# A change to a kernel

A Trainium2 kernel in raw Bass. Each change is traced through the code before it is run; then its result is given, and at the end why.

## The inputs

From the reference program:

~~~python
D_MODEL = 1024
BATCH = 1
SEQ = 512
DEPTH = 1
HEAD_DIM = 64
ATTN_SCALE = HEAD_DIM ** -0.5
QBLK = 128
A_HEADS = 8
A_LATENT = 128
IDX_HEADS = 8
IDX_DIM = 64
IDX_SCALE = (IDX_HEADS * IDX_DIM) ** -0.5
TOPK_MAX = 256
B_HEADS = 4
C_GROUPS = ((128, 1), (512, 4), (2048, 16))
C_HEADS_PER_GROUP = 4
C_HEADS = C_HEADS_PER_GROUP * len(C_GROUPS)
N_BUCKETS = 32
MAX_DISTANCE = 2048
N_BIAS_HEADS = A_HEADS + B_HEADS + C_HEADS
D_FF = -(-8 * D_MODEL // (3 * 256)) * 256
N_BRANCH = 3
IN_SPLITS = (A_HEADS * HEAD_DIM, A_LATENT, IDX_HEADS * IDX_DIM, IDX_DIM, IDX_HEADS,
             B_HEADS * 2 * HEAD_DIM, B_HEADS * 2 * HEAD_DIM, B_HEADS * 2 * HEAD_DIM,
             C_HEADS * HEAD_DIM, C_HEADS * HEAD_DIM, C_HEADS * HEAD_DIM,
             D_MODEL, D_MODEL, D_MODEL)
IN_WIDTH = sum(IN_SPLITS)
EPS = 1e-6
kernel_name = 'hybrid_dsa_diff_dilated_gated_block'
_drawn_inputs = setup_inputs
def setup_inputs(seed: int = 0) -> dict:
    key = jax.random.key(seed)
    ks = jax.random.split(key, 24)
    f32 = jnp.float32
    nrm = lambda k, shape, s: jax.random.normal(k, shape, f32) * s
    gain = lambda k, shape: 1.0 + 0.02 * jax.random.normal(k, shape, f32)
    L, D = DEPTH, D_MODEL
    return {
        'x': nrm(ks[0], (BATCH, SEQ, D), 1.0),
        'c': nrm(ks[1], (BATCH, D), 1.0),
        'w_ada': nrm(ks[2], (L, D, 6 * D), D ** -0.5),
        'b_ada': nrm(ks[3], (L, 6 * D), 0.02),
        'g_norm1': gain(ks[4], (L, D)),
        'w_in': nrm(ks[5], (L, D, IN_WIDTH), D ** -0.5),
        'w_uk': nrm(ks[6], (L, A_HEADS, HEAD_DIM, A_LATENT), HEAD_DIM ** -0.5),
        'w_uv': nrm(ks[7], (L, A_HEADS, A_LATENT, HEAD_DIM), A_LATENT ** -0.5),
        'g_kv': gain(ks[8], (L, A_LATENT)),
        'lam_q1': nrm(ks[9], (L, HEAD_DIM), 0.1),
        'lam_k1': nrm(ks[10], (L, HEAD_DIM), 0.1),
        'lam_q2': nrm(ks[11], (L, HEAD_DIM), 0.1),
        'lam_k2': nrm(ks[12], (L, HEAD_DIM), 0.1),
        'g_subln': gain(ks[13], (L, 2 * HEAD_DIM)),
        'w_branch_a': nrm(ks[14], (L, A_HEADS * HEAD_DIM, D), (A_HEADS * HEAD_DIM) ** -0.5),
        'w_branch_b': nrm(ks[15], (L, B_HEADS * 2 * HEAD_DIM, D), (B_HEADS * 2 * HEAD_DIM) ** -0.5),
        'w_branch_c': nrm(ks[16], (L, C_HEADS_PER_GROUP * HEAD_DIM, D), (C_HEADS_PER_GROUP * HEAD_DIM) ** -0.5),
        'w_out': nrm(ks[17], (L, D, D), D ** -0.5),
        'g_norm2': gain(ks[18], (L, D)),
        'w_gate_up': nrm(ks[19], (L, D, 2 * D_FF), D ** -0.5),
        'w_down': nrm(ks[20], (L, D_FF, D), D_FF ** -0.5),
        'rel_bias': nrm(ks[21], (N_BUCKETS, N_BIAS_HEADS), 0.5),
        'g_final': gain(ks[22], (D,)),
    }
def setup_inputs(seed=0):
    import zlib
    import numpy as np
    out = dict(_drawn_inputs(seed))
    spreads = {}
    factors = {'g_norm1': 4.097,
     'g_kv': 8.0,
     'lam_q1': 22.987,
     'lam_k1': 34.566,
     'lam_k2': 40.128,
     'g_subln': 28.778,
     'g_norm2': 4.641,
     'g_final': 8.138,
     'lam_q2': 8.0}
    for name, (base, spread) in spreads.items():
        noise = np.random.default_rng([zlib.crc32(name.encode()), seed]).standard_normal(out[name].shape)
        drawn = base * np.exp(spread * noise) if base else spread * noise
        out[name] = __import__('jax').numpy.asarray(drawn.astype(out[name].dtype))
    for name, factor in factors.items():
        out[name] = (out[name] * factor).astype(out[name].dtype)
    return out
~~~

## The kernel

This version passes the check below. Parts that the changes do not touch are left out, as marked.

~~~python
from contextlib import ExitStack
import concourse.bass as bass
from concourse import mybir
F32 = mybir.dt.float32
F32R = mybir.dt.float32r
ALU = mybir.AluOpType
ACT = mybir.ActivationFunctionType
P = 128
D = 1024
S = 512
KT = D // P
NBLK = S // P
DH = 64
A_H, B_H, C_H = 8, 4, 4
DFF = 2816
FT = DFF // P
CW = 256
TOPK = 128
EPS = 1e-6
# ... lines 20 to 25 left out
COL_AQ, COL_AKV, COL_IQ, COL_IKW = 0, 512, 640, 1152
# ... lines 27 to 37 left out
TL_A, TL_CQK, TL_CV, TL_ATT = 0, 14, 26, 30
# ... lines 39 to 92 left out
        if dense_at(v) is not None and 0 in dense_at(v)[1]:
# ... lines 94 to 110 left out
TL_DN = TL_GU + 44
# ... lines 112 to 115 left out
def hybrid_block(nc, a, out):
    ctx = ExitStack()
    def place(name, at_kb, shape, dt=F32):
        return nc.alloc_sbuf_tensor_at(name, shape, dt, offset=16512 + int(at_kb * 1024))
    def sem(name):
        return ctx.enter_context(nc.semaphore(name))
    with ctx:
        h_hi = place("h_hi", 0, [P, KT, S], F32R)
        h_lo = place("h_lo", 16, [P, KT, S], F32R)
        w_raw = [place(f"w_raw{s}", 32 + 8 * s, [P, KT, CW]) for s in range(2)]
        w_hi = [place(f"w_hi{s}", 48 + 8 * s, [P, KT, CW], F32R) for s in range(2)]
        w_lo = [place(f"w_lo{s}", 64 + 8 * s, [P, KT, CW], F32R) for s in range(2)]
        ident = place("ident", 80, [P, P])
        ones = place("ones", 80.5, [P, P])
        gkv = place("gkv", 81, [P, P])
        cst = place("cst", 81.5, [P, 768])
        R = 84.5
        x_nat = place("x_nat", R + 33, [P, NBLK, D])
        junk = [place(f"junk{b}", R + 49 + 4 * b, [P, D]) for b in range(2)]
        prow = place("prow", R + 57, [P, P])
        onehot = place("onehot", R + 58, [33, ROW_W])
        relb = place("relb", R + 64.5, [33, 24])
        brow = place("brow", R + 65, [24, ROW_W])
# ... lines 139 to 147 stand in the diff
        score = place("score", R + 12, [P, 1152])
        iq_split = place("iq_split", R + 103, [P, 8, S], F32R)
        ik_hi = place("ik_hi", R + 17, [P, S], F32R)
        ik_lo = place("ik_lo", R + 19, [P, S], F32R)
        iw_T = place("iw_T", R + 27, [P, S])
        relu_t = [place(f"relu_t{b}", R + at, [P, S]) for b, at in enumerate((21, 23, 29, 31))]
# ... lines 154 to 212 left out
        b_ada, g_n1, g_n2, g_fin, c_col, g_sub = (pcol[:, 0:48], pcol[:, 48:56], pcol[:, 56:64], pcol[:, 64:72],
                                                  pcol[:, 72:80], pcol[:, 80:81])
        c_exp, c_act, mod, amp1, amp2 = col(8), col(8), col(48), col(8), col(8)
        shift1, scale1, gate1, shift2, scale2, gate2 = (mod[:, 8 * j:8 * j + 8] for j in range(6))
        g_sub_s = col(1)
        ms_x, rs_x, ms_kv, rs_kv, ms_n, rs_n = (col(4) for _ in range(6))
# ... lines 219 to 225 left out
            return ctx.enter_context(nc.psum_tensor(name, [P, S], F32))
        tile_ps = [bank("tile_ps0"), bank("tile_ps1")]
        s_ps = [bank("s_ps0"), bank("s_ps1")]
# ... lines 229 to 234 stand in the diff
        w_loaded = [sem("w_loaded0"), sem("w_loaded1")]
        w_hi_made = [sem("w_hi_made0"), sem("w_hi_made1")]
        w_split = [sem("w_split0"), sem("w_split1")]
        tile_made = [sem("tile_made0"), sem("tile_made1")]
        tile_out = [sem("tile_out0"), sem("tile_out1")]
        vec_in = sem("vec_in")
# ... lines 241 to 247 stand in the diff
        ada3_in = [sem(f"ada3_in{j}") for j in range(4)]
        ada3_added = sem("ada3_added")
# ... lines 250 to 255 stand in the diff
        wc_in = sem("wc_in")
        pe0 = sem("pe0")
        brow_out = sem("brow_out")
# ... lines 259 to 268 left out
        x_sq = sem("x_sq")
        pow_in = sem("pow_in")
        pow_out = sem("pow_out")
        x_scaled = sem("x_scaled")
        xt_made = sem("xt_made")
        xt_read = sem("xt_read")
        h_full_made = sem("h_full_made")
        h_hi_made = sem("h_hi_made")
        h_ready = sem("h_ready")
# ... lines 278 to 281 left out
        iq_hi_made = sem("iq_hi_made")
# ... lines 283 to 341 left out
        def wait_tile_made(eng, t, i=0, per=0):
            b, k = use(t, i, per)
            eng.wait_ge(tile_made[b], k + 1)
# ... lines 345 to 367 left out
        def cols(c0, n):
            return w_in[:, c0:c0 + n].rearrange("(k p) n -> p k n", p=P)
        @block.sync
        def _(sp):
            n_loaded = [0, 0]
            def load(n, parts):
                s, k = use(n)
                if k:
                    sp.wait_ge(w_split[s], k)
                for kt, c0, src in parts:
                    sp.dma_start(w_raw[s][:, 0:kt, c0:c0 + src.shape[2]], src).then_inc(w_loaded[s], 16)
                    n_loaded[s] += 1
            for r0, n, src in ((72, 8, a["c"][0]), (48, 8, a["g_norm1"][0]), (0, 48, a["b_ada"][0]),
                               (56, 8, a["g_norm2"][0]), (64, 8, a["g_final"]), (80, 1, a["g_subln"][0])):
                sp.dma_start(prow[r0:r0 + n, :], src.rearrange("(r n) -> r n", n=P)).then_inc(vec_in, 16)
            for b in range(2):
# ... lines 384 to 395 stand in the diff
            load(5, [(KT, 0, cols(COL_CV, CW))])
            f0, f1 = n_loaded
            assert (f0, f1) == (4, 3)
            with sp.Fori(0, 3) as i:
                for j, c0 in enumerate((COL_CQ, COL_CK)):
                    s, k = use(CH_CQK + j, i, 2)
                    sp.wait_ge(w_split[s], k)
                    sp.dma_start(w_raw[s][:], w_in[:, bass.ds(c0 + i * CW, CW)].rearrange("(k p) n -> p k n", p=P)) \
# ... lines 404 to 428 left out
            for n in range(A_H + B_H):
# ... lines 430 to 441 left out
                if n == 2:
                    load(21, [(KT, 0, cols(COL_Z + D, CW))])
                if n == 6:
                    load(22, [(KT, 0, cols(COL_Z + 2 * D, CW))])
                if n == 10:
                    load(23, [(4, 0, branch_cols("w_branch_a", 0))])
                if n == 11:
                    load(24, [(4, 0, branch_cols("w_branch_b", 0))])
# ... lines 450 to 456 stand in the diff
                             .rearrange("(k p) n -> p k n", p=P)).then_inc(ada2_in[j % 2], 16)
            for g in range(1, 4):
                ch = chunk_z(g)
                load(ch + 0, [(KT, 0, cols(COL_Z + g * CW, CW))])
                load(ch + 1, [(4, 0, branch_cols("w_branch_a", g))])
# ... lines 462 to 503 left out
        def _(pool):
            pool.memset(ident[:], 0.0).then_inc(pool_seq, 1)
            pool.memset(ones[:], 1.0).then_inc(consts, 1)
# ... lines 507 to 513 left out
            for j, n in enumerate(("lam_q1", "lam_k1", "lam_q2", "lam_k2")):
                pool.dma_start(lamv[:, j, :], a[n].to_broadcast([P, DH])).then_inc(small_in, 16)
# ... lines 516 to 519 left out
            def power(n, dst, src, w):
                pool.wait_ge(pow_in, n)
                pool.tensor_tensor(dst, src, half[:, 0:w], ALU.pow).then_inc(pow_out, 1)
            pool.wait_ge(consts, 2)
            power(1, rs_x, ms_x, 4)
            pool.wait_ge(brow_out, 3)
            for r0, n, c0, w, f0 in ((0, 12, ROW_AB, W_AB, FL_AB), (12, 4, ROW_C0, W_C0, FL_C0),
# ... lines 527 to 533 stand in the diff
                h, i = divmod(v - MIX_A, 4)
                if i == 0:
                    return
# ... lines 537 to 541 left out
                pool.tensor_tensor(tm[v % 2][:, 0:w], table_of(v), score[:, off:off + w], ALU.add) \
                    .then_inc(masked, 1)
            for v in range(MIX_A - 1, MIX_B + 16 + 1):
                if MIX_A <= v + 1 < MIX_B:
                    mask_table(v + 1)
                if MIX_A <= v - 1 < MIX_B:
                    pool.wait_ge(recip_made, v - MIX_A)
                    b = nl_of(v - 1)[0][:, 0:width_of(v - 1)]
                    pool.tensor_scalar(b, b, recip[:, v - 1:v], 1.0, ALU.mult, ALU.mult).then_inc(normed, 1)
                if MIX_B <= v - 1 < N_MIX:
# ... lines 552 to 554 left out
                    pool.tensor_scalar(b, b, recip[:, k:k + 1], neg_lam, ALU.mult, ALU.mult).then_inc(normed, 1)
# ... lines 556 to 559 left out
            def add_squares(m, total, src, made):
                pool.wait_ge(made, m + 1)
                n = 2 + 2 * (total + m)
                if m:
                    pool.tensor_tensor(sq_t[:], src, src, ALU.mult).then_inc(pool_seq, 1)
                    pool.wait_ge(pool_seq, n + 1)
                    pool.tensor_tensor(sq_acc[:], sq_acc[:], sq_t[:], ALU.add).then_inc(pool_seq, 1)
                else:
                    pool.tensor_tensor(sq_acc[:], src, src, ALU.mult).then_inc(pool_seq, 2)
# ... lines 569 to 573 left out
            for kt in range(KT):
# ... lines 575 to 577 left out
                pool.tensor_scalar(n_u[kt % 2][:], n_t[:, kt, :], amp2[:, kt:kt + 1], shift2[:, kt:kt + 1],
                                   ALU.mult, ALU.add).then_inc(n_u_made, 1)
# ... lines 580 to 584 left out
        def _(pe):
            def chunk_ready(n, i=0, per=0):
                s, k = use(n, i, per)
                pe.wait_ge(w_split[s], k + 1)
                return s
# ... lines 590 to 594 left out
            def project(s, t, x_hi, x_lo, kts, m0, mw=P, i=0, per=0, first=True, last=True, ready=None):
                b = tile_start(t, i, per) if first else use(t, i, per)[0]
                for n, (kw, kx) in enumerate(kts):
                    wh, wl = w_hi[s][:, kw, m0:m0 + mw], w_lo[s][:, kw, m0:m0 + mw]
                    start, stop = first and n == 0, last and n == len(kts) - 1
                    if ready is not None:
                        pe.wait_ge(ready, n + 1)
# ... lines 602 to 604 left out
                if last:
                    mm.then_inc(tile_made[b], 1)
                return mm, b
            straight = [(k, k) for k in range(KT)]
            def project_two(n, t, i=0, per=0, tper=0, mw=(P, P), x=(h_hi, h_lo), kts=straight, ready=None):
                s = chunk_ready(n, i, per)
                for m in range(2):
                    project(s, t + m, *x, kts, m * P, mw[m], i, tper, ready=None if m else ready)
            def mod_columns(sums, n, m0, i=0):
                for m in range(n):
                    mm = pe.matmul(mod_ps[:, bass.ds(m0 + m + 8 * i, 1)], sums[:, m * P:(m + 1) * P], ones[:, 0:1],
                                   start=True, stop=True)
                mm.then_inc(mod_made, 1)
            pe.wait_ge(vec_in, 16 * 6)
            pe.wait_ge(consts, 4)
            pe.transpose(s_ps[0][:, 0:81], prow[0:81, :], ident[0:81, 0:81]).then_inc(pe0, 1)
            pe.wait_ge(oh_in, 32)
            for j in range(3):
                pe.matmul([t_ps[0], t_ps[1], s_ps[1]][j][0:24, :], relb[:, :], onehot[:, j * S:(j + 1) * S],
# ... lines 624 to 640 stand in the diff
                if n >= 4:
                    pe.wait_ge(idx_relu, n - 3)
                ps = [s_ps[0], s_ps[1], t_ps[0], t_ps[1]][n % 4]
                pe.matmul(ps[:, 0:P * (i + 1)], iq_split[:, h, i * P:(i + 1) * P],
                          ik_hi[:, 0:P * (i + 1)], start=True, stop=False)
                pe.matmul(ps[:, 0:P * (i + 1)], iq_split[:, h, i * P:(i + 1) * P],
                          ik_lo[:, 0:P * (i + 1)], start=False, stop=True).then_inc(idx_made, 1)
            s = chunk_ready(3)
            project(s, 6, h_hi, h_lo, straight, 0)
# ... lines 650 to 664 left out
            for r in range(NBLK):
                b = tile_start(10 + r)
                for q, n in enumerate(index_steps(10 + r)):
# ... lines 668 to 672 left out
                    if q == 2:
                        mm.then_inc(tile_made[b], 1)
# ... lines 675 to 903 left out
            for m in range(4):
                for c in range(3):
                    s = chunk_ready(CH_DN + 3 * m + c)
                    kts = [(k, c * KT + k) for k in range(min(KT, FT - c * KT))]
                    for half_ in range(2):
                        mm, _ = project(s, TL_DN + 2 * m + half_, f_hi, f_lo, kts, half_ * P,
# ... lines 910 to 926 left out
        def _(act):
            def make_hi(n, t_before, i=0, per=0, tper=0, used=None, kt=KT):
# ... lines 929 to 934 left out
                nc.scalar.activation(w_hi[s][:, 0:kt, :], w_raw[s][:, 0:kt, :], ACT.Copy).then_inc(w_hi_made[s], 1)
            def evacuate(t, dst, scale=1.0, i=0, per=0, width=S, parts=P):
                wait_tile_made(act, t, i, per)
                b = t % 2
                nc.scalar.activation(dst, tile_ps[b][0:parts, 0:width], ACT.Copy, scale=scale) \
                    .then_inc(tile_out[b], 1)
            act.wait_ge(cols_ready, 1)
            act.activation(c_exp, c_col, ACT.Exp, scale=-1.0).then_inc(c_exp_made, 1)
            for b in range(NBLK):
                if b % 2 == 0:
                    act.wait_ge(x_in[b // 2], 16)
                if b >= 2:
# ... lines 947 to 972 stand in the diff
            for t in (2, 3):
                query_hi(t)
# ... lines 975 to 977 left out
            act.activation(ik_hi[0:DH, :], tile_ps[1][0:DH, :], ACT.Copy)
            act.activation(ik_hi[DH:P, :], tile_ps[1][0:DH, :], ACT.Copy)
            act.activation(iw_T[64:72, :], tile_ps[1][64:72, :], ACT.Copy, scale=IDX_SCALE).then_inc(ik_hi_made, 1)
# ... lines 981 to 1013 left out
            for i in range(3):
                for j, scale in enumerate((-ATTN_SCALE, 1.0)):
                    make_hi(CH_CQK + 2 * i + j + 1, TL_CQK + 4 * i + 2 * j - 1)
                    for m in range(2):
                        t, dst = TL_CQK + 4 * i + 2 * j + m, cqk[:, 2 * i + 6 * j + m, :]
# ... lines 1019 to 1056 left out
            for v in range(N_STEP):
# ... lines 1058 to 1066 left out
                for p in products_at(v - 1):
                    if uv_after(p) is not None:
                        h = uv_after(p)
                        d0 = DH * (h % 2)
# ... lines 1071 to 1090 left out
                for p in products_at(v):
# ... lines 1092 to 1097 left out
                    if MIX_B <= p and p % 4 == 3:
# ... lines 1099 to 1102 left out
                        for i in range(NBLK):
                            act.activation(junk_b[:, i * P:(i + 1) * P], o_ps[g % 2][:, i * P:(i + 1) * P], ACT.Square,
                                           scale=P ** -0.5, accum_out=ms_b[:, 4 * h + i:4 * h + i + 1]) \
# ... lines 1106 to 1148 left out
            for kt in range(KT):
                act.wait_ge(n_made, kt + 1)
                act.activation(h_hi[:, kt, :], n_t[:, kt, :], ACT.Identity, bias=shift2[:, kt:kt + 1],
                               scale=amp2[:, kt:kt + 1]).then_inc(h2_hi_made, 1)
            with act.Fori(0, 11) as i:
                make_hi(CH_GU + 1, TL_GU - 1, i, 2, 4)
                for m in range(2):
# ... lines 1156 to 1158 left out
                    act.activation(silu_t[:, m, :], tile_ps[m][:], ACT.Silu).then_inc(tile_out[m], 1)
                make_hi(CH_GU + 2, TL_GU + 1, i, 2, 4)
                for m in range(2):
                    b, k = use(TL_GU + 2 + m, i, 4)
                    act.wait_ge(tile_out[b], k + 1)
                    act.activation(f_hi[:, bass.ds(2 * i + m, 1), :], f_t[:, m, :], ACT.Copy).then_inc(f_hi_made, 1)
            for m in range(4):
# ... lines 1166 to 1176 left out
                for half_ in range(2):
                    t = 2 * m + half_
                    act.wait_ge(x2_made, t + 1)
                    act.activation(x2g[:, t, :], x1[:, t, :], ACT.Copy, scale=g_fin[:, t:t + 1]).then_inc(x2g_made, 1)
            act.wait_ge(pow_out, 8)
            for b in range(NBLK):
                act.wait_ge(ot_made[0], b + 1)
                act.activation(o_nat[:, b, 0:512], out_bank(b, 0)[:], ACT.Copy,
                               scale=rs_n[:, b:b + 1]).then_inc(o_done[0], 1)
        @block.vector
        def _(dve):
            steps = [0]
            def link(ins):
                steps[0] += 1
                ins.then_inc(dve_seq, 1)
                dve.wait_ge(dve_seq, steps[0])
            def make_lo(n, i=0, per=0, kt=KT):
                s, k = use(n, i, per)
                dve.wait_ge(w_hi_made[s], k + 1)
                dve.tensor_tensor(w_lo[s][:, 0:kt, :], w_raw[s][:, 0:kt, :], w_hi[s][:, 0:kt, :].bitcast(F32),
                                  ALU.subtract) \
                    .then_inc(w_split[s], 1)
            dve.memset(relb[32:33, :], 1.0).then_inc(consts, 1)
            dve.wait_ge(pe0, 1)
            dve.tensor_copy(pcol, s_ps[0][:, 0:81]).then_inc(cols_ready, 1)
            dve.wait_ge(c_exp_made, 1)
# ... lines 1203 to 1237 stand in the diff
                                               scale=1.0, scalar=0.0, op0=ALU.mult, op1=ALU.add,
                                               accum_out=lam_s[:, j:j + 1])
            ins.then_inc(lam_dot, 1)
            dve.tensor_scalar(g_sub_s, g_sub, 1.0 - LAM_INIT, None, ALU.mult)
            dve.wait_ge(lam_exped, 1)
            link(dve.tensor_tensor(neg_lam, lam_e[:, 1:2], lam_e[:, 0:1], ALU.subtract))
            dve.tensor_scalar(neg_lam, neg_lam, -LAM_INIT, None, ALU.add)
# ... lines 1245 to 1251 stand in the diff
                query_lo(2 * n - 4)
                query_lo(2 * n - 3)
                make_lo(n)
            dve.wait_ge(ik_hi_made, 1)
            for d1 in (0, DH):
                ins = dve.tensor_tensor(ik_lo[d1:d1 + DH, :], tile_ps[1][0:DH, :], ik_hi[0:DH, :].bitcast(F32),
                                        ALU.subtract)
            ins.then_inc(tile_out[1], 1)
            make_lo(4)
# ... lines 1261 to 1264 left out
            def index_add(n):
                h, i = n // 3, n % 3 + 1
                c0, w = blocks[i]
# ... lines 1268 to 1274 left out
            for n in range(24):
# ... lines 1276 to 1278 left out
                if n == 12:
                    dve.wait_ge(kv_sq, NBLK)
                    dve.tensor_scalar(ms_kv, ms_kv, EPS, None, ALU.add).then_inc(pow_in, 1)
                if n == 13:
                    make_lo(6)
                if n == 17:
                    dve.wait_ge(pow_out, 2)
                    for b in range(NBLK):
                        ins = dve.scalar_tensor_tensor(out=kv_nat[:, b, :], in0=o_ps[1][:, b * P:(b + 1) * P],
                                                       scalar=rs_kv[:, b:b + 1], in1=gkv[:], op0=ALU.mult,
                                                       op1=ALU.mult)
                    ins.then_inc(kv_norm, 1)
            dve.wait_ge(idx_added, 24)
            def select_keys(group, done, n_ops, i=0, per=0):
                n = done
                before = {}
                for _ in range(4):
                    for blk in group:
                        c0, w = blocks[blk]
# ... lines 1298 to 1301 left out
                        dve.max(top8[:, 8 * blk - 8:8 * blk], score[:, c0:c0 + w]).then_inc(topk_seq, 1)
                        n += 1
                        before[blk] = n
                    for blk in group:
                        c0, w = blocks[blk]
# ... lines 1307 to 1364 left out
            for v in range(N_STEP):
                if v < N_MIX:
                    shift(subs_of(v)[0])
                for p in products_at(v - 1):
                    if uv_after(p) is not None:
                        h = uv_after(p)
                        d0 = DH * (h % 2)
# ... lines 1372 to 1392 left out
                for p in products_at(v):
                    if p < MIX_A and p % 4 == 3:
                        g = p // 4
                        dve.wait_ge(o_made[g % 2], g // 2 + 1)
                        dst = o_near[:, g, :] if g < 4 else o_far[:, g - 4, 0:CW]
# ... lines 1398 to 1414 left out
                if v == 43:
# ... lines 1416 to 1420 left out
                    for g in range(2):
                        ins = dve.tensor_tensor(c_wgt[:, 16 * g:16 * g + 16], c_exp2[:, 16 * g:16 * g + 16], c_den,
                                                ALU.mult)
                    link(ins)
                if 43 <= v < 43 + NBLK:
                    b = v - 43
                    for g, o in enumerate((o_near[:, b, :], o_far[:, b, 0:CW])):
                        o_h = o.rearrange("p (h e) -> p h e", e=DH)
                        w_h = c_wgt[:, 16 * g + 4 * b:16 * g + 4 * b + 4].unsqueeze(2).to_broadcast([P, 4, DH])
                        ins = dve.tensor_tensor(o_h, o_h, w_h, ALU.mult)
# ... lines 1431 to 1434 left out
                if v >= 71 and (v - 71) % 4 == 0 and h < B_H:
                    dve.wait_ge(ob_sq, 4 * h + 4)
                    cols4 = ms_b[:, 4 * h:4 * h + 4]
                    dve.tensor_scalar(cols4, cols4, EPS, None, ALU.add).then_inc(pow_in, 1)
                h = (v - 72) // 4
                if v >= 72 and (v - 72) % 4 == 0 and h < B_H:
                    g = MIX_B // 4 + h
                    dve.wait_ge(pow_out, 3 + h)
# ... lines 1443 to 1446 left out
                    for i in range(NBLK):
                        ins = dve.tensor_scalar(olat[:, i * P:(i + 1) * P], o_ps[g % 2][:, i * P:(i + 1) * P],
                                                rs_b[:, 4 * h + i:4 * h + i + 1], None, ALU.mult)
                    ins.then_inc(ob_scaled, 1)
# ... lines 1451 to 1459 left out
            def product(t, dst, gate):
                wait_tile_made(dve, t)
                dve.tensor_tensor(dst, tile_ps[t % 2][:], gate, ALU.mult).then_inc(tile_out[t % 2], 1)
            def add_ada2(n, j):
                b = j % 2
                dve.wait_ge(ada2_in[b], 32 * n + 16 * (j // 2 + 1))
                for k in range(2 * j, 2 * j + 2):
                    if k:
                        dve.wait_ge(ada2_added, 8 * n + k)
# ... lines 1469 to 1475 stand in the diff
                for m in range(2):
                    n = 2 * g + m
                    dve.wait_ge(mg_hi_made, n + 1)
                    dve.tensor_tensor(mg_lo[:, n, :], mg[:, m, :], mg_hi[:, n, :].bitcast(F32), ALU.subtract) \
                        .then_inc(mg_split, 1)
            def merge_two(g):
                for m in range(2):
                    dve.wait_ge(tile_out[m], use(tile_z(g) + (8 if g else 2) + m)[1] + 1)
                    dve.tensor_tensor(mg[:, m, :], mg[:, m, :], gate_t[:, m, :], ALU.add).then_inc(gate_seq, 1)
            def merge_three(g, t0, gate):
# ... lines 1486 to 1488 left out
                for m in range(2):
                    wait_tile_out(dve, t0 + m)
                    dve.tensor_tensor(mg[:, m, :], mg[:, m, :], gate_t[:, m, :], ALU.add).then_inc(merged, 1)
# ... lines 1492 to 1503 left out
            for g in range(1, 4):
# ... lines 1505 to 1516 left out
                for m in range(2):
                    wait_tile_out(dve, tl + 4 + m)
                    product(tl + 8 + m, gate_t[:, m, :], sig_b[:, m, :])
                    if m == 0:
                        make_lo(ch + 5)
                merge_two(g)
# ... lines 1523 to 1529 stand in the diff
            def add_ada3(k):
                if k % 2 == 0:
                    dve.wait_ge(ada3_in[k // 2], 16)
                if k:
                    dve.wait_ge(ada3_added, k)
                    dve.scalar_tensor_tensor(out=ada3_sum[:], in0=ada3[:, k, :], scalar=c_act[:, k:k + 1],
                                             in1=ada3_sum[:], op0=ALU.mult, op1=ALU.add).then_inc(ada3_added, 1)
# ... lines 1537 to 1539 left out
            for m in range(KT):
# ... lines 1541 to 1547 left out
                dve.tensor_tensor(x1[:, m, :], s_ps[m % 2][:], y_t[m % 2][:], ALU.add).then_inc(x1_made, 1)
            def mean_square(n):
                dve.wait_ge([x1_made, x2_made][n - 1], KT)
                dve.tensor_tensor(sq_last[:], x1[:, KT - 1, :], x1[:, KT - 1, :], ALU.mult).then_inc(last_sq, 1)
                dve.wait_ge(ssq_made, n)
                sums = t_ps[0][:, 0:8 * NBLK].rearrange("p (r e) -> p r e", e=8)[:, :, 0]
                dve.tensor_scalar(ms_n, sums, 1.0 / D, EPS, ALU.mult, ALU.add).then_inc(pow_in, 1)
            mean_square(1)
            dve.wait_ge(pow_out, 7)
            for b in range(NBLK):
                ins = dve.tensor_scalar(diag[:, b, :], ident[:], rs_n[:, b:b + 1], None, ALU.mult)
            ins.then_inc(diag_made, 1)
            dve.wait_ge(rstd_made, 1)
            for kt in range(KT + 2):
                if kt < KT:
                    dve.tensor_tensor(n_t[:, kt, :], x1[:, kt, :], t_ps[1][:], ALU.mult).then_inc(n_made, 1)
                if kt >= 2:
                    k = kt - 2
                    dve.wait_ge(h2_hi_made, k + 1)
# ... lines 1567 to 1573 stand in the diff
                make_lo(CH_GU + 2, i, 2)
                for m in range(2):
                    b, k = use(TL_GU + m, i, 4)
                    dve.wait_ge(tile_out[b], k + 1)
                    wait_tile_made(dve, TL_GU + 2 + m, i, 4)
                    dve.tensor_tensor(f_t[:, m, :], tile_ps[m][:], silu_t[:, m, :], ALU.mult) \
# ... lines 1580 to 1585 left out
            for m in range(4):
# ... lines 1587 to 1589 left out
                for half_ in range(2):
                    t = 2 * m + half_
                    wait_tile_out(dve, TL_DN + t)
                    dve.tensor_tensor(x1[:, t, :], x1[:, t, :], yd_t[half_][:], ALU.add).then_inc(x2_made, 1)
            mean_square(2)
            dve.wait_ge(pow_out, 8)
            for b in range(NBLK):
                dve.wait_ge(ot_made[1], b + 1)
                dve.tensor_scalar(o_nat[:, b, 512:1024], out_bank(b, 1)[:], rs_n[:, b:b + 1], None,
                                  ALU.mult).then_inc(o_done[1], 1)
# ... lines 1600 to 1611 left out
    def fill(c0, dist, seen, step=1):
# ... lines 1613 to 1637 left out
~~~

## The check

Each version is built for the chip and then run in the instruction-level simulator with its race detector on. The run must end, and the outputs must be finite and agree with the reference within bounds. A version can fail by a data race, a semaphore race, a deadlock, NaN or inf, wrong values, a read of memory that it has not written, or a refusal by the build. The simulator fills memory that was never written with NaN and refuses most reads of bytes that still belong to an earlier tile.

## Change 1, to the kernel above

~~~diff
--- before.py
+++ after.py
@@ -139,9 +139,11 @@
         lamv = place("lamv", R + 71.5, [P, 4, DH])
         lamj = place("lamj", R + 73, [P, 2, DH])
         x_T = place("x_T", R + 0, [P, KT, S])
-        ada1_at = [[4 * k for k in range(8)], [R + 16 + 4 * k for k in range(4)] + [R + 75 + 4 * k for k in range(4)]]
-        ada1 = [[place(f"ada1_{g}_{k}", ada1_at[g][k], [P, D]) for k in range(KT)] for g in range(2)]
-        ada1_sum = [place(f"ada1_sum{g}", R + 103 + 4 * g, [P, D]) for g in range(2)]
+        ada1_at = [[0, 4, 8, 12], [20, 24, 28, R + 16], [R + 20, R + 24, R + 28, R + 75], [R + 79, R + 83, R + 87, R + 91]]
+        ada1 = [[place(f"ada1_{q}_{j}", ada1_at[q][2 * j], [P, 4, CW]) for j in range(2)] for q in range(4)]
+        ada1_sc = [[place(f"ada1_sc{q}_{j}", ada1_at[q][2 * j + 1], [P, 4, CW]) for j in range(2)] for q in range(4)]
+        ada1_sum = [place(f"ada1_sum{q}", R + 103 + 2 * q, [P, 2, CW]) for q in range(4)]
+        h_full = [place(f"h_full{b}", R + 95 + 2 * b, [P, S]) for b in range(2)]
         aq_T = place("aq_T", R + 0, [P, 4, S])
         kv_T = place("kv_T", R + 8, [P, S])
         kv_nat = place("kv_nat", R + 10, [P, NBLK, P])
@@ -229,6 +231,7 @@
         t_ps = [bank("t_ps0"), bank("t_ps1")]
         o_ps = [bank("o_ps0"), bank("o_ps1")]
         mod_ps = o_ps[0]
+        query_ps = [tile_ps[0], tile_ps[1], s_ps[0], s_ps[1]]
         row_dram = nc.dram_tensor("row_flat", [1, FL_W], F32, kind="Internal").ap()
         rep_dram = nc.dram_tensor("row_copies", [P, FL_W], F32, kind="Internal").ap()
         far_dram = nc.dram_tensor("far_rows", [S, CW + 8], F32, kind="Internal").ap()
@@ -241,7 +244,8 @@
         x_in = [sem("x_in0"), sem("x_in1")]
         oh_in = sem("oh_in")
         small_in = sem("small_in")
-        ada1_in = [[sem(f"ada1_in{g}_{k}") for k in range(KT)] for g in range(2)]
+        ada1_in = [[sem(f"ada1_in{q}_{j}") for j in range(2)] for q in range(4)]
+        amp_ready = sem("amp_ready")
         ada1_added = sem("ada1_added")
         ada2_in = [sem("ada2_in0"), sem("ada2_in1")]
         ada2_added = sem("ada2_added")
@@ -250,6 +254,7 @@
         gate2_ready = sem("gate2_ready")
         sig0_made = sem("sig0_made")
         mod_made = sem("mod_made")
+        mod1_made = sem("mod1_made")
         consts = sem("consts")
         seen_made = sem("seen_made")
         topk_step = sem("topk_step")
@@ -384,12 +389,14 @@
                 sp.dma_start(x_nat[:, 2 * b:2 * b + 2, :],
                              a["x"][0, 2 * b * P:2 * (b + 1) * P].rearrange("(b p) d -> p b d", p=P)) \
                     .then_inc(x_in[b], 16)
-            for g in range(2):
-                for k in range(KT):
-                    sp.dma_start(ada1[g][k][:], a["w_ada"][0][k * P:(k + 1) * P, g * D:(g + 1) * D]) \
-                        .then_inc(ada1_in[g][k], 16)
-            load(0, [(KT, 0, cols(COL_IQ, CW))])
-            load(1, [(KT, 0, cols(COL_IQ + CW, CW))])
+            for q in range(4):
+                for j in range(2):
+                    for g, dst in enumerate((ada1, ada1_sc)):
+                        c0 = g * D + q * CW
+                        sp.dma_start(dst[q][j][:], a["w_ada"][0][4 * j * P:4 * (j + 1) * P, c0:c0 + CW]
+                                     .rearrange("(k p) n -> p k n", p=P)).then_inc(ada1_in[q][j], 16)
+                if q < 2:
+                    load(q, [(KT, 0, cols(COL_IQ + q * CW, CW))])
             load(2, [(KT, 0, cols(COL_AKV, P)), (KT, P, cols(COL_IKW, 72))])
             load(3, [(KT, 0, cols(COL_AQ, CW))])
             load(4, [(KT, 0, cols(COL_AQ + CW, CW))])
@@ -450,7 +457,8 @@
                     sp.dma_start(w_raw[0][:, 4:6, :], branch_cols("w_branch_c", 0)).then_inc(wc_in, 16)
             def load_ada2(n, j):
                 if j < 2:
-                    sp.wait_ge(mod_made, n + 2)
+                    if n:
+                        sp.wait_ge(mod_made, n)
                 else:
                     sp.wait_ge(ada2_added, 8 * n + 2 * (j - 1))
                 sp.dma_start(ada2[j % 2][:], a["w_ada"][0][2 * j * P:2 * (j + 1) * P, (n + 2) * D:(n + 3) * D]
@@ -527,7 +535,15 @@
                                      (16, 4, ROW_C1, W_C1, FL_C1), (20, 4, ROW_C2, W_C1, FL_C2)):
                 pool.dma_start(row_dram[0, f0:f0 + n * w].rearrange("(n w) -> n w", w=w), brow[r0:r0 + n, c0:c0 + w]) \
                     .then_inc(rows_stored, 16)
+            for kt in range(KT):
+                pool.wait_ge(amp_ready, kt // 2 + 1)
+                pool.wait_ge(xt_read, kt + 1)
+                if kt >= 2:
+                    pool.wait_ge(h_ready, kt - 1)
+                pool.tensor_scalar(h_full[kt % 2][:], x_T[:, kt, :], amp1[:, kt:kt + 1], shift1[:, kt:kt + 1],
+                                   ALU.mult, ALU.add).then_inc(h_full_made, 1)
             pool.wait_ge(rows_stored, 16 * 4)
+            pool.wait_ge(h_ready, KT)
             pool.dma_start(rep_dram, row_dram.to_broadcast([P, FL_W])).then_inc(rows_copied, 16)
             power(2, rs_kv, ms_kv, 4)
             def mask_table(v):
@@ -624,17 +640,53 @@
                           start=True, stop=True).then_inc(pe0, 1)
             pe.wait_ge(x_scaled, NBLK)
             pe.wait_ge(brow_out, 3)
-            for kt in range(KT):
+            def turn_x(kt):
                 if kt >= 4:
                     pe.wait_ge(xt_read, kt - 3)
                 for r in range(NBLK):
                     mm = pe.transpose(xt_bank(kt)[:, r * P:(r + 1) * P], x_nat[:, r, kt * P:(kt + 1) * P], ident[:])
                 mm.then_inc(xt_made, 1)
-            for g in range(2):
-                pe.wait_ge(ada1_added, KT * (g + 1))
-                mod_columns(ada1_sum[g], 8, 8 * g)
-            project_two(0, 0, ready=h_ready)
-            project_two(1, 2)
+            def mod_quarter(q):
+                pe.wait_ge(ada1_added, (KT - 1) * (q + 1))
+                pe.wait_ge(ada1_in[q][1], 32)
+                for g, last in enumerate((ada1, ada1_sc)):
+                    for m in range(2):
+                        o = mod_ps[:, 8 * g + 2 * q + m:8 * g + 2 * q + m + 1]
+                        pe.matmul(o, ada1_sum[q][:, g, m * P:(m + 1) * P], ones[:, 0:1], start=True, stop=False)
+                        mm = pe.matmul(o, last[q][1][:, 3, m * P:(m + 1) * P], c_act[:, KT - 1:KT], start=False,
+                                       stop=True)
+                mm.then_inc(mod1_made, 1)
+            def query_part(t, kts):
+                s, m0 = t // 2, t % 2 * P
+                for kt in kts:
+                    pe.wait_ge(h_ready, kt + 1)
+                    wh, wl = w_hi[s][:, kt, m0:m0 + P], w_lo[s][:, kt, m0:m0 + P]
+                    pe.matmul(query_ps[t][:], wh, h_hi[:, kt, :], start=kt == 0, stop=False)
+                    pe.matmul(query_ps[t][:], wh, h_lo[:, kt, :], start=False, stop=False)
+                    mm = pe.matmul(query_ps[t][:], wl, h_hi[:, kt, :], start=False, stop=kt == KT - 1)
+                if KT - 1 in kts:
+                    mm.then_inc(tile_made[t % 2], 1)
+            for kt in range(4):
+                turn_x(kt)
+            mod_quarter(0)
+            for kt in range(4, KT):
+                turn_x(kt)
+            chunk_ready(0)
+            for t in range(2):
+                query_part(t, range(0, 2))
+            mod_quarter(1)
+            for t in range(2):
+                query_part(t, range(2, 4))
+            mod_quarter(2)
+            chunk_ready(1)
+            pe.wait_ge(xt_read, 6)
+            for t in range(2, 4):
+                query_part(t, range(0, 4))
+            for t in range(4):
+                query_part(t, range(4, 6))
+            mod_quarter(3)
+            for t in range(4):
+                query_part(t, range(6, 8))
             project_two(2, 4, mw=(P, 72))
             def index_scores(n):
                 h, i = n // 3, n % 3 + 1
@@ -947,26 +999,38 @@
                     act.wait_ge(x_sq, b - 1)
                 act.activation(junk[b % 2][:], x_nat[:, b, :], ACT.Square, scale=D ** -0.5,
                                accum_out=ms_x[:, b:b + 1]).then_inc(x_sq, 1)
-            act.wait_ge(pow_out, 1)
-            for b in range(NBLK):
-                act.activation(x_nat[:, b, :], x_nat[:, b, :], ACT.Copy, scale=rs_x[:, b:b + 1]).then_inc(x_scaled, 1)
             for j, ps in enumerate((t_ps[0], t_ps[1], s_ps[1])):
                 act.wait_ge(pe0, j + 2)
                 act.activation(brow[:, j * S:(j + 1) * S], ps[0:24, :], ACT.Copy).then_inc(brow_out, 1)
-            for kt in range(KT):
+            act.wait_ge(pow_out, 1)
+            for b in range(2):
+                act.activation(x_nat[:, b, :], x_nat[:, b, :], ACT.Copy, scale=rs_x[:, b:b + 1]).then_inc(x_scaled, 1)
+            def copy_x(kt):
                 act.wait_ge(xt_made, kt + 1)
                 act.activation(x_T[:, kt, :], xt_bank(kt)[:], ACT.Copy).then_inc(xt_read, 1)
+            def hidden_hi(q):
+                act.wait_ge(amp_ready, q + 1)
+                for kt in (2 * q, 2 * q + 1):
+                    act.activation(h_hi[:, kt, :], x_T[:, kt, :], ACT.Identity, bias=shift1[:, kt:kt + 1],
+                                   scale=amp1[:, kt:kt + 1]).then_inc(h_hi_made, 1)
+            for kt in range(4):
+                copy_x(kt)
             make_hi(0, None)
-            for kt in range(KT):
-                act.wait_ge(h_full_made, kt + 1)
-                act.activation(h_hi[:, kt, :], x_T[:, kt, :], ACT.Copy).then_inc(h_hi_made, 1)
+            act.wait_ge(xt_read, 2)
+            hidden_hi(0)
+            for kt in range(4, KT):
+                copy_x(kt)
+            act.wait_ge(xt_read, KT)
+            hidden_hi(1)
             make_hi(1, None)
+            hidden_hi(2)
+            hidden_hi(3)
             act.wait_ge(lam_dot, 1)
             act.activation(lam_e, lam_s, ACT.Exp).then_inc(lam_exped, 1)
             def query_hi(t):
                 wait_tile_made(act, t)
-                act.activation(iq_split[0:DH, 2 * t, :], tile_ps[t % 2][0:DH, :], ACT.Copy)
-                act.activation(iq_split[DH:P, 2 * t + 1, :], tile_ps[t % 2][DH:P, :], ACT.Copy).then_inc(iq_hi_made, 1)
+                act.activation(iq_split[0:DH, 2 * t, :], query_ps[t][0:DH, :], ACT.Copy)
+                act.activation(iq_split[DH:P, 2 * t + 1, :], query_ps[t][DH:P, :], ACT.Copy).then_inc(iq_hi_made, 1)
             for t in (0, 1):
                 query_hi(t)
             make_hi(2, 1)
@@ -1203,35 +1267,48 @@
             link(dve.tensor_scalar(c_exp, c_exp, 1.0, None, ALU.add))
             link(dve.reciprocal(c_exp, c_exp))
             link(dve.tensor_tensor(c_act, c_exp, c_col, ALU.mult))
-            for g in range(2):
-                for k in range(KT):
-                    n = KT * g + k
-                    dve.wait_ge(ada1_in[g][k], 16)
+            dve.wait_ge(x_sq, NBLK)
+            dve.tensor_scalar(ms_x, ms_x, EPS, None, ALU.add).then_inc(pow_in, 1)
+            dve.wait_ge(pow_out, 1)
+            for b in range(2, NBLK):
+                dve.tensor_scalar(x_nat[:, b, :], x_nat[:, b, :], rs_x[:, b:b + 1], None, ALU.mult) \
+                    .then_inc(x_scaled, 1)
+            def add_quarter(q):
+                for k in range(KT - 1):
+                    n = (KT - 1) * q + k
+                    dve.wait_ge(ada1_in[q][k // 4], 32)
+                    for_both = [(ada1_sum[q][:, g, :], w[q][k // 4][:, k % 4, :]) for g, w in enumerate((ada1, ada1_sc))]
                     if k:
                         dve.wait_ge(ada1_added, n)
-                        dve.scalar_tensor_tensor(out=ada1_sum[g][:], in0=ada1[g][k][:], scalar=c_act[:, k:k + 1],
-                                                 in1=ada1_sum[g][:], op0=ALU.mult, op1=ALU.add).then_inc(ada1_added, 1)
-                    else:
-                        dve.tensor_scalar(ada1_sum[g][:], ada1[g][0][:], c_act[:, 0:1], None, ALU.mult) \
-                            .then_inc(ada1_added, 1)
-                    if n == 1:
-                        dve.wait_ge(x_sq, NBLK)
-                        dve.tensor_scalar(ms_x, ms_x, EPS, None, ALU.add).then_inc(pow_in, 1)
-            make_lo(0)
-            dve.wait_ge(mod_made, 2)
-            link(dve.tensor_tensor(mod[:, 0:16], mod_ps[:, 0:16], b_ada[:, 0:16], ALU.add))
-            link(dve.scalar_tensor_tensor(out=amp1, in0=scale1, scalar=1.0, in1=g_n1, op0=ALU.add, op1=ALU.mult))
-            dve.wait_ge(xt_read, KT)
-            for kt in range(KT + 1):
-                if kt < KT:
-                    dve.tensor_scalar(x_T[:, kt, :], x_T[:, kt, :], amp1[:, kt:kt + 1], shift1[:, kt:kt + 1],
-                                      ALU.mult, ALU.add).then_inc(h_full_made, 1)
-                if kt:
-                    k = kt - 1
-                    dve.wait_ge(h_hi_made, k + 1)
-                    dve.tensor_tensor(h_lo[:, k, :], x_T[:, k, :], h_hi[:, k, :].bitcast(F32), ALU.subtract) \
+                    for g, (total, w) in enumerate(for_both):
+                        if k:
+                            ins = dve.scalar_tensor_tensor(out=total, in0=w, scalar=c_act[:, k:k + 1], in1=total,
+                                                           op0=ALU.mult, op1=ALU.add)
+                        else:
+                            ins = dve.tensor_scalar(total, w, c_act[:, 0:1], None, ALU.mult)
+                    ins.then_inc(ada1_added, 1)
+            def amplitude(q):
+                dve.wait_ge(mod1_made, q + 1)
+                for g in range(2):
+                    c0 = 8 * g + 2 * q
+                    ins = dve.tensor_tensor(mod[:, c0:c0 + 2], mod_ps[:, c0:c0 + 2], b_ada[:, c0:c0 + 2], ALU.add)
+                link(ins)
+                dve.scalar_tensor_tensor(out=amp1[:, 2 * q:2 * q + 2], in0=scale1[:, 2 * q:2 * q + 2], scalar=1.0,
+                                         in1=g_n1[:, 2 * q:2 * q + 2], op0=ALU.add, op1=ALU.mult).then_inc(amp_ready, 1)
+            def hidden_lo(q):
+                for kt in (2 * q, 2 * q + 1):
+                    dve.wait_ge(h_hi_made, kt + 1)
+                    dve.wait_ge(h_full_made, kt + 1)
+                    dve.tensor_tensor(h_lo[:, kt, :], h_full[kt % 2][:], h_hi[:, kt, :].bitcast(F32), ALU.subtract) \
                         .then_inc(h_ready, 1)
-            make_lo(1)
+            for q in range(4):
+                add_quarter(q)
+                amplitude(q)
+                if q == 0:
+                    make_lo(0)
+                hidden_lo(q)
+                if q == 1:
+                    make_lo(1)
             dve.wait_ge(small_in, 16 * 5)
             for j in range(2):
                 ins = dve.tensor_tensor_reduce(out=lamj[:, j, :], in0=lamv[:, 2 * j, :], in1=lamv[:, 2 * j + 1, :],
@@ -1245,7 +1322,7 @@
             def query_lo(t):
                 dve.wait_ge(iq_hi_made, t + 1)
                 for h, (d0, d1) in ((2 * t, (0, DH)), (2 * t + 1, (DH, 0))):
-                    ins = dve.tensor_tensor(iq_split[d1:d1 + DH, h, :], tile_ps[t % 2][d0:d0 + DH, :],
+                    ins = dve.tensor_tensor(iq_split[d1:d1 + DH, h, :], query_ps[t][d0:d0 + DH, :],
                                             iq_split[d0:d0 + DH, h, :].bitcast(F32), ALU.subtract)
                 ins.then_inc(tile_out[t % 2], 1)
             for n in (2, 3):
@@ -1469,7 +1546,8 @@
                         dve.scalar_tensor_tensor(out=ada2_sum[:], in0=ada2[b][:, k % 2, :], scalar=c_act[:, k:k + 1],
                                                  in1=ada2_sum[:], op0=ALU.mult, op1=ALU.add).then_inc(ada2_added, 1)
                     else:
-                        dve.wait_ge(mod_made, n + 2)
+                        if n:
+                            dve.wait_ge(mod_made, n)
                         dve.tensor_scalar(ada2_sum[:], ada2[b][:, 0, :], c_act[:, 0:1], None, ALU.mult) \
                             .then_inc(ada2_added, 1)
             def merge_lo(g):
@@ -1523,7 +1601,7 @@
                 for m in range(2):
                     wait_tile_out(dve, tl + 6 + m)
                 merge_three(g, tl + 10, sig_a)
-            dve.wait_ge(mod_made, 5)
+            dve.wait_ge(mod_made, 3)
             link(dve.tensor_tensor(mod[:, 16:40], mod_ps[:, 16:40], b_ada[:, 16:40], ALU.add))
             dve.scalar_tensor_tensor(out=amp2, in0=scale2, scalar=1.0, in1=g_n2, op0=ALU.add, op1=ALU.mult) \
                 .then_inc(mod2_ready, 1)
@@ -1567,7 +1645,7 @@
                     dve.wait_ge(n_u_made, k + 1)
                     dve.tensor_tensor(h_lo[:, k, :], n_u[k % 2][:], h_hi[:, k, :].bitcast(F32), ALU.subtract) \
                         .then_inc(h2_ready, 1)
-            dve.wait_ge(mod_made, 6)
+            dve.wait_ge(mod_made, 4)
             dve.tensor_tensor(mod[:, 40:48], mod_ps[:, 40:48], b_ada[:, 40:48], ALU.add).then_inc(gate2_ready, 1)
             with dve.Fori(0, 11) as i:
                 make_lo(CH_GU + 1, i, 2)
~~~

### Trace

1. The diff, hunk by hunk.
- Placement: `ada1` becomes four quarters by two halves, shift (`ada1`) and scale (`ada1_sc`), each [P,4,CW] = 4 KiB; `ada1_sum` four at R+103+2q; new `h_full` at R+95 and R+97.
- `query_ps` names tile_ps0/1 and s_ps0/1. New semaphores `amp_ready`, `mod1_made`; `ada1_in` is now 4x2.
- sp: loads per quarter, with `load(0)`, `load(1)` interleaved; `load_ada2` waits shift by two.
- pool: writes `h_full`; waits `h_ready` before the rep DMA.
- pe: `turn_x`, `mod_quarter`, `query_part`.
- act: brow copies moved, x scaling split, `hidden_hi`, `query_hi` from `query_ps`.
- dve: x scaling for b=2,3, `add_quarter`, `amplitude`, `hidden_lo`, `query_lo`; `mod_made` constants lowered by two.

2. Space. Flattened in KiB: 0,4,8,12,20,24,28,R+16,R+20,R+24,R+28,R+75,R+79,R+83,R+87,R+91. The last ends at R+95. h_full takes R+95..R+99, the sums R+103..R+111. x_T takes R+0..R+16. x_nat starts at R+33, and R+28+4=R+32 stays below it. lamj at R+73 is 2*64*4=512 bytes, so it ends at R+73.5. Offset 16 is skipped, so 16..20 is free. The highest sum end, R+111, equals the old end. No pair in this set overlaps.

3. h_hi occupies 0..16 and h_lo 16..32, over ada1 quarter 0 and part of quarter 1. Which quarter lies under which kt? h_hi kt covers 2kt..2kt+2; h_lo kt covers 16+2kt..18+2kt. Quarter 0: `ada1[0][0]` at 0, `ada1_sc[0][0]` at 4, `ada1[0][1]` at 8, `ada1_sc[0][1]` at 12, so h_hi kt 0..7 covers quarter 0. Quarter 1: 20, 24, 28, R+16. h_lo kt0,1 is at 16..20, free; kt2,3 at 20..24; kt4,5 at 24..28; kt6,7 at 28..32. h_hi(0) follows amp_ready>=1, which follows mod1_made>=1, and that follows the PE reads of quarter 0 and the DVE sums. h_lo(2) follows amplitude(1), so quarter 1 has been read by DVE and by PE (`mod1_made` 2). Closed.

4. `mod_quarter` reads `last[q][1][:,3,...]`, k=7, under `ada1_in[q][1]` 32. Two DMAs of 16 each share that semaphore, and only the full 32 is awaited; closed. Sums: seven ops per quarter increment `ada1_added` once, on the second op, value 7(q+1). PE waits 7(q+1). Does the second op's increment cover the first op (g=0)? The DVE queue is strict FIFO; the passing kernel relies on the last of several, as in `ins.then_inc(kv_norm, 1)`. Within `add_quarter`, k waits n = 7q+k: k=1 waits 1. Correct. Both halves of the sums are ordered. c_act was written under `link`; PE reads it after ada1_added, which orders it.

5. mod_ps accumulation: o is a single column; the start matmul sets the flag and the next accumulates in it. start=True clears the bank's bits over all quadrants, but each column finishes its pair before the next start. Data in other columns stays. Operands: the stationary one is F32, `ones[:,0:1]` F32. c_act is F32 (a column of small state). Legal. Bank conflict: `amplitude(q)` reads mod_ps on DVE while PE might write mod_ps for q+1? `mod_quarter(q+1)` waits ada1_added>=7(q+2), which DVE produces after amplitude(q). Closed. Do other users of o_ps[0] read it now? The later `mod_columns` for ada2 write columns from 16 on; the other users are unchanged and later.

6. `mod_made` lowered: before, two mod_columns calls gave 2; now they are gone. `load_ada2(n,j<2)` waited n+2, now n, with none for n=0. The waits 5 to 3 and 6 to 4 match. Any hidden waits on `mod_made` elsewhere would be in left-out lines. For n=0 no `mod_made` wait guards the ada2 buffers; formerly mod_made>=2 was early and closed nothing about later tenants of the area, except ada1. The intervening load waits on w_split order it far later.

7. pe: are `query_ps[2,3]`=s_ps0, s_ps1 free? s_ps0 was read by DVE `pcol` copy (cols_ready). s_ps1 was read by act for brow; PE waits brow_out 3. xt_bank is in left-out lines; `kt>=4` waits xt_read kt-3, so four banks rotate. The added `pe.wait_ge(xt_read, 6)` before t=2,3 suggests the banks of kt 4,5 are s_ps, and kt 6,7 another pair. For t=0,1 in tile_ps0/1: query_part(0, 0..1) waits h_ready 1, nothing more. If xt_bank is [s_ps0,s_ps1,t_ps0,t_ps1] then kt 4,5 use s_ps, and xt_read>=6 frees them; tile_ps is untouched. If it holds tile_ps, then kt 6,7 could collide. However, h_ready>=1 requires h_hi(0), before copy 4..7 on act, so that case would depend on the unseen order. The choice of 6 fits s_ps first, and `index_scores` uses the same order of four.

8. Deadlock walk. PE: x_scaled 4 needs act b=0,1 and dve b=2,3. DVE: x_sq 4, pow_in 1, pow_out 1 from pool after consts 2. Pool then waits brow_out 3. Act: brow waits pe0 2..4; PE waits vec_in, consts 4, oh_in; then act waits pow_out. Fine. PE turns 0..3; act copies 4 (xt_read 4), `make_hi(0)` waits w_loaded 0. sp issues it after quarter 0. Act waits xt_read 2, amp_ready 1. PE mod_quarter(0) needs only DVE add_quarter(0), so amp_ready=1 arrives. Act hidden_hi(0), pool h_full 0,1 (amp_ready 1, xt_read 1,2). DVE make_lo(0) after w_hi_made 0; hidden_lo(0): h_hi_made 1,2, h_full_made 1,2; h_ready 2. PE meanwhile turns 4..7: wait xt_read 1..4, available. Act copies 4..7, hidden_hi(1) needs amp_ready 2: DVE add_quarter(1), PE has chunk_ready(0), query_part 0..1 (h_ready 2), mod_quarter(1). Next DVE hidden_lo(1) h_ready 4, make_lo(1) needs w_hi_made1, from act after hidden_hi(1). PE query kt 2,3, mod_quarter(2) waits ada1_added 21: DVE reaches it. chunk_ready(1) done earlier. kt 4,5 need h_ready 6 after amplitude(2). mod_quarter(3), then h_ready 8. No cycle.

9. Pool h_full: kt>=2 waits h_ready kt-1, so the reader of kt-2 is done. Pool reads amp1/shift1 written by DVE: amp_ready on the amp op, shift linked through `link(ins)`. The pool reads x_T after xt_read; act also reads x_T, reads only. Nothing writes x_T now until aq_T (R+0), kv_T R+8, kv_nat R+10, score R+12. Who orders the pool reads of x_T before aq_T is written? h_ready 8 includes h_full_made 8, and PE's queries wait on it. Closed. Quarters 1..2 at R+16.. overlie ik_hi, ik_lo, relu_t (R+21..33), iw_T; they are written after tile work that follows h_ready 8. iq_split at R+103..R+119 overlies `ada1_sum`: its writes follow tile_made from queries after mod_quarter(3). Closed.

10. tile_made semantics. Queries 0,1 use tile_ps0/1, then 2,3 inc `tile_made[0]`,`[1]` to 2 without waiting on tile_out of 0,1, since the bank differs. act waits tile_made[0]>=1 for t=0, >=2 for t=2. Both increments come from PE in order. Then project_two(2, 4): `tile_start` waits tile_out[0]>=2, from query_lo(0), query_lo(2). tile_out[b] increments come only from DVE query_lo. Closed. Later writers of s_ps0/1: `index_scores` need iq splits, and wait idx hi/lo in lines left out; scores for head h=0 only need queries of t=0, yet write s_ps0. PE order puts project 4,5 first, and its tile_start waits tile_out 2 on both, hence query_lo(2),(3) are done. Closed.

11. `query_hi` for t=1: act reads tile_ps1 while PE might write it? PE writes it again only at project 5. DVE reads the same bank after iq_hi_made; fine. Act hidden in the same bank as DVE `query_lo(t)`? Act moves to query_ps[t+1], another bank. PE's four groups interleave in separate banks, so start bits do not clear each other.

12. wh/wl, h_hi, h_lo are F32R against F32R. Stationary w_lo/w_hi reuse: w_split etc. for load(2) reusing slot 0 waits w_split[0]>=1, only w_raw. But w_hi[0] for chunk 2: make_hi(2, 1) waits that PE is done with chunk 0, through `t_before`=1: tile_made[1]>=1, made by query_part(1, 6..8). Chunk 0 readers are t=0,1. The final loop order t=0,1,2,3 sets tile_made[1]=1 after both. make_hi(3,...) waits t=3: tile_made[1]>=2, after t=2,3. DVE make_lo follows w_hi_made. Closed.

13. x_nat: act b=0,1 writes after x_sq; `pow_out` 1 implies all x_sq. DVE writes b=2,3 likewise after x_sq 4. x_scaled now has two incrementing engines, but PE waits for the full total 4. brow reads and the removed DVE `xt_read KT` wait: hidden_lo does not read x_T. The race on `h_hi` F32R rounding versus `h_full` computed on pool: h_lo = h_full - h_hi, so small differences are absorbed. Act's self wait `xt_read` covers its same-engine read of x_T.

14. `rep_dram` DMA now waits h_ready 8 in the pool; no one before h_ready needs rows_copied. sq_t users etc. are late. `junk` at R+49..57, and quarter 3 at R+75..95: tenants onehot R+58..64, brow R+65 (24 rows of 1536*4=6 KiB) to R+71. No overlap.

15. Weighing. Every new sharing closes on a printed wait. The riskiest access is `query_part` on s_ps0/1 after the transposes, closed by `pe.wait_ge(xt_read, 6)` if `xt_bank` starts with the s banks, whose definition is left out. The forecast is that the version passes.

Verdict before the run: it passes the check (chance of passing: 77 in 100).

### Result

The version passed the check. It also gave the right result on a Trainium2 chip.

## Why change 1 passed

A near version failed with a data race:

~~~text
RaceCondition: Single-core race (core 0)
WRITE(ada2_0_149) without proper synchronization with prior op READ(ada2_0_149) which is DVE instruction #599, but this WRITE is only synchronized with DVE instructions through #598. The current op is SDMA packets on HWDGE queue of SP (qSPDynamicHW) engines 0,1,2,3,4,5,6,7,8,9,10,11,12,13,14,15 (#82 on engine 0).
[cut]
~~~

From that version to this one:

~~~diff
--- before.py
+++ after.py
@@ -255,4 +255,5 @@
         sig0_made = sem("sig0_made")
         mod_made = sem("mod_made")
+        mod1_made = sem("mod1_made")
         consts = sem("consts")
         seen_made = sem("seen_made")
@@ -457,5 +458,6 @@
             def load_ada2(n, j):
                 if j < 2:
-                    sp.wait_ge(mod_made, n + 2)
+                    if n:
+                        sp.wait_ge(mod_made, n)
                 else:
                     sp.wait_ge(ada2_added, 8 * n + 2 * (j - 1))
@@ -654,5 +656,5 @@
                         mm = pe.matmul(o, last[q][1][:, 3, m * P:(m + 1) * P], c_act[:, KT - 1:KT], start=False,
                                        stop=True)
-                mm.then_inc(mod_made, 1)
+                mm.then_inc(mod1_made, 1)
             def query_part(t, kts):
                 s, m0 = t // 2, t % 2 * P
@@ -1287,5 +1289,5 @@
                     ins.then_inc(ada1_added, 1)
             def amplitude(q):
-                dve.wait_ge(mod_made, q + 1)
+                dve.wait_ge(mod1_made, q + 1)
                 for g in range(2):
                     c0 = 8 * g + 2 * q
@@ -1545,5 +1547,6 @@
                                                  in1=ada2_sum[:], op0=ALU.mult, op1=ALU.add).then_inc(ada2_added, 1)
                     else:
-                        dve.wait_ge(mod_made, n + 2)
+                        if n:
+                            dve.wait_ge(mod_made, n)
                         dve.tensor_scalar(ada2_sum[:], ada2[b][:, 0, :], c_act[:, 0:1], None, ALU.mult) \
                             .then_inc(ada2_added, 1)
@@ -1599,5 +1602,5 @@
                     wait_tile_out(dve, tl + 6 + m)
                 merge_three(g, tl + 10, sig_a)
-            dve.wait_ge(mod_made, 5)
+            dve.wait_ge(mod_made, 3)
             link(dve.tensor_tensor(mod[:, 16:40], mod_ps[:, 16:40], b_ada[:, 16:40], ALU.add))
             dve.scalar_tensor_tensor(out=amp2, in0=scale2, scalar=1.0, in1=g_n2, op0=ALU.add, op1=ALU.mult) \
@@ -1643,5 +1646,5 @@
                     dve.tensor_tensor(h_lo[:, k, :], n_u[k % 2][:], h_hi[:, k, :].bitcast(F32), ALU.subtract) \
                         .then_inc(h2_ready, 1)
-            dve.wait_ge(mod_made, 6)
+            dve.wait_ge(mod_made, 4)
             dve.tensor_tensor(mod[:, 40:48], mod_ps[:, 40:48], b_ada[:, 40:48], ALU.add).then_inc(gate2_ready, 1)
             with dve.Fori(0, 11) as i:
~~~

The place most easily broken is the reuse of the `ada2` buffers. For n ≥ 1, `load_ada2(n, 0)` overwrites `ada2[0]`, last read by DVE at k = 4 and 5 of round n−1. The preceding printed wait, `sp.wait_ge(ada2_added, 8 * n + 2 * (j - 1))` at j = 3, covers only k = 0 to 3. `mod_made` must therefore mean that round n−1 is complete.

In the near version each quarter incremented `mod_made` while the load waited for `n + 2`. Four quarter increments replaced the two that this threshold assumed, so round 1's threshold of 3 was already met. SP could reload `ada2[0]` with a late read unordered. The message names that buffer, a missing DVE #599 and a sync through #598; #599 is likely the k = 4 read.

Here `mm.then_inc(mod1_made, 1)` takes the quarters off the shared count, and `if n: sp.wait_ge(mod_made, n)` counts only finished `ada2` rounds. The DVE start of `ada2_sum` and the final waits, 5 to 3 and 6 to 4, drop by the same two. Round 0 has no earlier `ada2` round to protect. The deciding rule comes from the code: a cumulative threshold must count every increment on that semaphore that can come before the one it waits for, and that one. The message confirms the consequence.

The trace in hindsight. The forecast was right. Step 6 decided the semaphore part: it matched n + 2 to n, 5 to 3 and 6 to 4. It did not name the `ada2[0]` reuse at k = 4 and 5 that this wait protects. Step 15 is false in "Every new sharing closes on a printed wait": the definition of `xt_bank` is left out, as its next sentence admits, so the s bank sharing closes only on a guess. Two smaller statements are also false. Step 7 says that the first `query_part` waits for "h_ready 1, nothing more": it waits for `h_ready` 1 and 2, after `chunk_ready(0)`. Step 14 puts quarter 3 at R+75..95: it lies at R+79..95, and R+75 holds the last block of quarter 2. Steps 7, 12 and 14 rest partly on left-out lines: the bank rotation, the `make_hi` wait and the readers of `rows_copied`. Step 6 also leaves the placement of `ada2` for n = 0 to unprinted lines. The pass, with the correct chip result, shows no failure there.

To carry over. When a change adds or removes increments on a cumulative semaphore, recount every threshold on it, including the waits that guard buffer reuse in later rounds. Name the last read each threshold must cover.
